# A change to a kernel

A Trainium2 kernel in raw Bass. Each change is traced through the code before it is run; then its result is given, and at the end why.

## The inputs

From the reference program:

~~~python
D_MODEL = 1024
BATCH = 1
SEQ = 256
DEPTH = 1
CONV_CH = D_MODEL // 2
CONV_K = 31
CONV_GROUPS = 8
POOL_CH = D_MODEL // 2
POOL_WINDOWS = (2, 4, 8, 16)
N_POOL_GROUPS = len(POOL_WINDOWS)
POOL_GROUP_CH = POOL_CH // N_POOL_GROUPS
POOL_GROUP_OUT = D_MODEL // N_POOL_GROUPS
N_BRANCH = 2
COL_A_VAL = CONV_CH
COL_A_GATE = 2 * CONV_CH
COL_POOL = 2 * CONV_CH + POOL_CH
COL_GATE_A = COL_POOL + D_MODEL
IN_COLS = COL_POOL + N_BRANCH * D_MODEL
D_FF = ((8 * D_MODEL // 3 + 127) // 128) * 128
FFN_K = 3
ALPHA = (2.0 * DEPTH) ** 0.25
BETA = (8.0 * DEPTH) ** -0.25
LN_EPS = 1e-5
N_MOD = 6
DEPTH_2 = 2
N_MIXERS = 3
GDN_DK = 128
GDN_DV = 128
GDN_HEADS = D_MODEL // GDN_DK
GDN_CONV = 4
GDN_CHUNK = 64
GDN_QK = GDN_HEADS * GDN_DK
GDN_V = GDN_HEADS * GDN_DV
GDN_IN = 2 * GDN_QK + 2 * GDN_V + 2 * GDN_HEADS
MOBA_DH = 128
MOBA_HEADS = D_MODEL // MOBA_DH
MOBA_BLOCK = 256
MOBA_TOPK = 3
MOBA_QBLOCK = 16
ROPE_THETA = 500000.0
ROPE_DIMS = MOBA_DH // 4
RET_DK = 256
def setup_inputs(seed=0):
    out = dict(first_inputs(seed))
    for name, value in second_inputs(seed + 1).items():
        if name != "x":
            out[name + "_2"] = value
    return out
def setup_inputs(seed=0):
    import zlib
    import numpy as np
    out = dict(_drawn_inputs(seed))
    spreads = {}
    factors = {'b_ada': 8.0,
     'b_dw_a': 8.0,
     'ln_a_g': 8.0,
     'ln_a_b': 49.013,
     'pool_scale': 8.0,
     'b_dw_f': 8.0,
     'a_norm_g_2': 22.712}
    for name, (base, spread) in spreads.items():
        noise = np.random.default_rng([zlib.crc32(name.encode()), seed]).standard_normal(out[name].shape)
        drawn = base * np.exp(spread * noise) if base else spread * noise
        out[name] = jnp.asarray(drawn.astype(out[name].dtype))
    for name, factor in factors.items():
        out[name] = (out[name] * factor).astype(out[name].dtype)
    return out
~~~

## The kernel

This version passes the check below. Parts that the changes do not touch are left out, as marked.

~~~python
from contextlib import ExitStack
import numpy as np
import concourse.bass as bass
from concourse import mybir
F = mybir.dt.float32
FR = mybir.dt.float32r
ALU = mybir.AluOpType
ACT = mybir.ActivationFunctionType
AX = mybir.AxisListType
P = 128
S = 256
D = 1024
NC = D // P
# ... lines 14 to 41 left out
DELTA_TILES = [*range(8, 24), *range(8)]
DELTA_AT = {23: ("low", 0), 0: ("blk", 0), 1: ("low", 1), 2: ("blk", 1), 3: ("inv", 0), 4: ("tm", 0), 5: ("inv", 1),
            6: ("tm", 1)}
def stream_plan():
# ... lines 46 to 69 left out
    plan, rows = [], [("ada", n) for n in range(16, 48)]
# ... lines 71 to 87 left out
class Ring:
    def __init__(self, first):
        self.n, self.out = 0, dict(first)
    def take(self, out_by):
        b = self.n % 4
        self.n += 1
        was, self.out[b] = self.out.get(b), out_by
        return b, was
def delta_order(do):
# ... lines 97 to 105 left out
    def tile(n, *between):
        for half in (0, 1):
            do["tile"](n, half)
            if len(between) > half and between[half]:
                for what in between[half]:
                    what()
    def then(name, *a):
        return lambda: do[name](*a)
    for n in range(8):
# ... lines 115 to 135 stand in the diff
        elif k == 3:
            do["kback"](1)
            do["lowT"](0)
        elif k == 4:
            do["kk"](1)
# ... lines 141 to 150 stand in the diff
    tile(12, [step], [step])
    do["turnT"](1)
    tile(13, [step], [step, then("vturn", 0), then("vturn", 2)])
    tile(14, [step], [step, then("solve", 0)])
    tile(15, [step, then("state", 0)], [step])
# ... lines 156 to 176 stand in the diff
    do["gturn"](3)
    for k in range(5, 8):
        do["gout"](k)
SHARED = {"first_norm": ("xbn", "xmv", "xrs", "xstat", "xn_v", "xT_v"), "first_act": ("silu_c", "xsd", "xn_a", "xT_a"),
          "pool": ("win_sum", "win", "pool_edge", "pool_rest", "mean_pool", "pooled"),
          "softmax": ("smax", "sneg", "psum", "prob"), "rotary": ("rope", "roped"),
          "softplus": ("soft", "gg", "gcum", "nbeg"),
# ... lines 184 to 197 left out
    def up(self, name, key=0):
        chain = SEM_OF.get(name, name)
        n = self.count[chain] = self.count.get(chain, 0) + 1
        if self.counting:
            assert (name, key) not in self.place, (name, key)
            self.place[name, key] = n
        assert self.place[name, key] == n, (name, key)
        return self.sem(name), 1
    def at(self, name, key=0):
        return self.sem(name), 1 if self.counting else self.place[name, key]
# ... lines 208 to 212 left out
    def wait_ge(self, sem, value):
        if self.passed.get(sem.name, 0) < value:
            self.passed[sem.name] = value
            self.g.wait_ge(sem, value)
class Counting:
    def wait_ge(self, sem, value):
        return self
    def then_inc(self, sem, value):
        return self
    def matmul(self, *a, **k):
        return self
    transpose = activation = tensor_tensor = tensor_scalar = scalar_tensor_tensor = tensor_copy = matmul
    tensor_reduce = reciprocal = stream_shuffle = tensor_tensor_reduce = memset = dma_start = bn_stats = bn_aggr = matmul
def program(nc, wts, head, vecs, csts, xtok, xT, low_dram, inv_dram, out):
    with ExitStack() as ctx:
# ... lines 228 to 237 left out
        ones = sb("ones", [P, 3, P])
# ... lines 239 to 243 left out
        xa = sb("xa", [P, NC, S])
        h = sb("h", [P, NC, S])
        hh = sb("hh", [P, NC, S], FR)
        hl = sb("hl", [P, NC, S], FR)
        B = [sb(f"B{i}", [P, NC, S]) for i in range(6)]
# ... lines 249 to 254 left out
        sm = sb("sm", [P, 256])
        blk = sb("blk", [64, 2, 256])
        bank = [ctx.enter_context(nc.psum_tensor(f"ps{i}", [P, 512], F)) for i in range(8)]
        def V(name, i=0, n=1):
            return vec[:, VOFF[name] + i:VOFF[name] + i + n]
        def C(name, a=0, b=None):
            n = dict(CST)[name]
            return cst[:, COFF[name] + a:COFF[name] + (n if b is None else b)]
        ident, b_ada, c_col = first[:, 0:P], first[:, P:P + 48], first[:, P + 48:P + 56]
        marks = Marks(sem)
        up, at = marks.up, marks.at
# ... lines 266 to 271 left out
        s_blk = [sem(f"s_blk{q}") for q in range(2)]
# ... lines 273 to 290 left out
        def veccol(name, i=0):
            return lambda k: V(name, 8 * i + k)
        def smv(o, n=2):
            return sm[:, o:o + 8 * n].rearrange("p (c n) -> p c n", c=n)
        cv = B[0]
        up_pad = B[1][:, :, :].rearrange("p c s -> p (c s)")[:, 0:4 * 272].rearrange("p (g s) -> p g s", g=4)
        win = [B[i][:, 0:5, :].rearrange("p c s -> p (c s)")[:, 0:1088].rearrange("p (g s) -> p g s", g=4)
# ... lines 298 to 304 stand in the diff
        lt = Z[:, 3072:5120].rearrange("p (g i s) -> p g i s", g=4, i=4)
        aT = Z[:, 0:2048].rearrange("p (g i s) -> p g i s", g=4, i=4)
        kd = Z[:, 5120:6144].rearrange("p (g i s) -> p g i s", g=2, i=4)
        tm, tT, rv, vn = groups(B[0]), groups(B[1]), groups(h), groups(vb)
        ktm, og = tT, tT
        lm = crow[:, :].rearrange("p (c i s) -> p c i s", c=2, i=4)
        qsq = crow[:, :].rearrange("p (u i s) -> p u i s", u=2, i=2)
        kss, krn, qss, mo, ocf = (smv(o) for o in (176, 192, 208, 224, 240))
        blk_low = ev[0:64, 0:2, :]
        bm = [[x[:, q, :].rearrange("p (i j) -> p i j", i=16) for x in (blk_low, blk)] for q in range(2)]
        def blocks(v, lv, side):
            return v.rearrange("p i (b h m) -> p i b h m", h=2, m=1 << lv)[:, :, :, side, :]
# ... lines 317 to 322 stand in the diff
        ss = lt
        pm = ev[:, :, :].rearrange("p a b -> p (a b)").rearrange("p (g i s) -> p g i s", g=2, i=4)
        qq, kk_, sw = B[2], B[3], B[4]
# ... lines 326 to 337 left out
        def sync(g, s):
# ... lines 339 to 341 left out
            for i in range(len(PLAN)):
# ... lines 343 to 346 left out
                elif i == 40:
                    g.dma_start(xa[:, :, :], xT).then_inc(s_x, 16)
# ... lines 349 to 355 left out
                if PLAN[i][0] == "gdn" and PLAN[i][1] in DELTA_AT:
# ... lines 357 to 364 left out
                    elif what == "blk":
                        s.wait_ge(s_low[q], 128)
                        g.dma_start(blk_low[:, q, :], low_dram[q].rearrange("n b i j -> (n b) (i j)")).then_inc(s_blk[q], 16)
                    elif what == "inv":
                        s.wait_ge(*at("inv", (q, 15)))
# ... lines 370 to 394 left out
        def tensor(g, s):
# ... lines 396 to 399 left out
            def three(o, wh, wl, xh, xl, first, last, flip=False):
                for n, (a, b) in enumerate(((wh, xh), (wh, xl), (wl, xh))):
                    l, r = (b, a) if flip else (a, b)
                    m = g.matmul(o, l, r, start=first and n == 0, stop=last and n == 2, skip_group_check=True)
                return m
            def norm(nid, y, made, nch, one, sq, bm, bv, warm=True):
                for k in range(nch):
                    s.wait_ge(*made(k))
                    m = g.matmul(bank[bm][:, 0:S], ones[:, one, :], y[:, k, :], start=k == 0, stop=k == nch - 1,
                                 skip_group_check=True)
# ... lines 410 to 412 left out
                for k in range(nch):
# ... lines 414 to 419 left out
                    m = g.matmul(bank[bv][:, 0:S], ones[:, one, :], sq[:, k, :], start=k == 0, stop=k == nch - 1,
                                 skip_group_check=True)
# ... lines 422 to 424 left out
            def tile(kind, n, b, h_of, free=None):
                j = UNIT[kind, n]
                wh, wl = slot(j)
                if free:
                    s.wait_ge(*free)
                s.wait_ge(*at("lo", j))
                for k in range(8):
                    s.wait_ge(*at("hl", (h_of, k)))
                    m = three(bank[b][:, 0:S], wh[:, k * P:k * P + P], wl[:, k * P:k * P + P], hh[:, k, :], hl[:, k, :],
                              k == 0, k == 7)
                m.then_inc(*up("unit", j))
            def first_tiles(units, banks, h_of, frees=()):
                for f in frees:
                    s.wait_ge(*f)
                for k in range(8):
                    s.wait_ge(*at("hl", (h_of, k)))
                    for (kind, n), b in zip(units, banks):
                        j = UNIT[kind, n]
                        wh, wl = slot(j)
                        s.wait_ge(*at("lo", j))
                        m = three(bank[b][:, 0:S], wh[:, k * P:k * P + P], wl[:, k * P:k * P + P], hh[:, k, :],
                                  hl[:, k, :], k == 0, k == 7)
                        if k == 7:
                            m.then_inc(*up("unit", j))
            def rows_in(kind, k, b0, xh, xl, made, first, last, frees=()):
                j = UNIT[kind, k]
                wh, wl = slot(j)
# ... lines 452 to 482 left out
            def conv(i):
                for t in range(4):
                    s.wait_ge(*at("diag", (i, t)))
                    s.wait_ge(*at("ya", t))
                    g.matmul(acc(0, t), cv[:, 4 + (n_diag[0] % 8) // 2, (n_diag[0] % 2) * P:(n_diag[0] % 2) * P + P],
                             ypad[:, t, 2 + i:2 + i + S], start=i == PE_TAPS[0] and t % 2 == 0, stop=i == 30,
                             skip_group_check=True).then_inc(*up("conv", (i, t)))
# ... lines 490 to 499 left out
            for n in range(8):
                if n == 2:
                    j = UNIT["pool", 0]
                    wh, wl = slot(j)
# ... lines 504 to 524 left out
            def ffn(kup, kdown, h_of, free0):
# ... lines 526 to 535 left out
                    if j >= 2:
                        down(j - 2)
                down(FF - 2)
# ... lines 539 to 545 stand in the diff
                return b
            def four(b, left, right):
                for i in range(4):
                    m = g.matmul(bank[b][:, i * P:i * P + P], left(i), right(i), start=i == 0, stop=True,
                                 skip_group_check=True)
# ... lines 551 to 554 left out
                return m
            def z(k):
                j = UNIT["gz", k]
# ... lines 558 to 566 stand in the diff
                                  hh[:, k, c * P:c * P + P], hl[:, k, c * P:c * P + P], k == 0, k == 7, flip=True)
                m.then_inc(*up("unit", j))
            def ba():
# ... lines 570 to 586 stand in the diff
                    m = g.matmul(bank[b][:, i * P:i * P + P], gg[:, c, hd:hd + 1].to_broadcast([P, P]), C("tri"),
                                 start=i == 0, stop=True, skip_group_check=True)
                m.then_inc(*up("rows", (c, q)))
# ... lines 590 to 603 stand in the diff
            def kturn(q):
                for c in range(2):
                    b = take_bank("ktm", (c, q))
                    s.wait_ge(*at("ksilu", 4 * q + 3))
                    four_turned(b, lambda i: kb[:, 4 * q + i, c * P:c * P + P]).then_inc(*up("kturn_mm", (c, q)))
# ... lines 609 to 613 left out
            def kk(q):
                for c in range(2):
# ... lines 616 to 618 left out
                    four(b, lambda i: kb[:, 4 * q + i, sl], lambda i: kb[:, 4 * q + i, sl]).then_inc(*up("kk", (c, q)))
# ... lines 620 to 627 left out
            def turnT(q):
                for c in range(2):
                    b = take_bank("turnT", (c, q))
                    s.wait_ge(s_tm[q], 256)
                    four_turned(b, lambda i: tm[:, 2 * c + q, i, :]).then_inc(*up("turnT_mm", (c, q)))
            def level_p(lv, r):
# ... lines 634 to 638 left out
                four(b, lambda i: lt[:, r, i, :], lambda i: tm[:, r, i, :]).then_inc(*up("P_mm", (lv, r)))
# ... lines 640 to 649 left out
            def vturn(r):
# ... lines 651 to 653 left out
                four_turned(b, lambda i: vb[:, 4 * q + i, c * P:c * P + P]).then_inc(*up("rv_mm", r))
            def solve(r):
# ... lines 656 to 659 left out
            def state(q):
# ... lines 661 to 664 left out
            def carry(q):
                b = take_bank("r1", q)
                s.wait_ge(*at("state", q))
                four(b, lambda i: kb[:, 4 * q + i, P:2 * P], lambda i: ss[:, q, i, :]).then_inc(*up("carry_mm", q))
            def qk(u):
                b = take_bank("attn", u)
                s.wait_ge(*at("qsilu", 2 * u + 1))
                for n in range(4):
                    hd, sl = 2 * u + n % 2, slice(n // 2 * P, n // 2 * P + P)
# ... lines 674 to 685 stand in the diff
                x = two(aT, u)
# ... lines 687 to 692 stand in the diff
                for n in (2, 3):
                    hd = 2 * u + n % 2
                    g.matmul(bank[b][:, n * P:n * P + P], qdec[:, hd, :], ss[:, q, hd % 4, :], start=n == 2, stop=False,
                             skip_group_check=True)
                s.wait_ge(*at("attnT", u))
# ... lines 698 to 703 left out
                m.then_inc(*up("o_mm", u))
            def gturn(u):
                b, x = take_bank("gl", u), two(og, u)
                s.wait_ge(*at("gated", u))
                for n in range(4):
                    m = g.transpose(bank[b][:, n * P:n * P + P], x[:, n % 2, n // 2, :], ident)
                m.then_inc(*up("gturn_mm", u))
# ... lines 711 to 720 stand in the diff
            def after(nid, made):
                norm(nid, xa, made, 8, 0, B[0], 4, 5)
            after("x3", lambda k: at("res", ("x3", k - k % 2)))
            ffn("w130", "w20", "x3", at("hl", ("x3", 0)))
            after("x4", lambda k: at("res", ("x4", k - k % 2)))
            first_tiles([("qkv", 0), ("qkv", 1), ("qkv", 2)], R3, "x4", [at("hl", ("x4", 0))])
# ... lines 727 to 737 left out
            def scores(hd):
# ... lines 739 to 742 left out
                g.matmul(bank[b][:, P:P + S], qq[:, hd, P:2 * P], kk_[:, hd, :], start=False, stop=True,
                         skip_group_check=True).then_inc(*up("scores", hd))
            for k in range(8):
                j = UNIT["vt", k]
                wh, wl = slot(j)
# ... lines 748 to 761 left out
            def apply(hd):
# ... lines 763 to 766 left out
                g.matmul(bank[b][:, 0:S], vv[:, 0, hd * P:hd * P + P], pT3[:, hd % 4, 0:S], start=True, stop=False,
                         skip_group_check=True)
                g.matmul(bank[b][:, P:S], vv[:, 1, hd * P:hd * P + P], pT3[:, hd % 4, 2 * P:3 * P], start=False, stop=True,
                         skip_group_check=True).then_inc(*up("applied", hd))
# ... lines 771 to 792 left out
        def scalar(g, s):
# ... lines 794 to 811 left out
            def norm_high(nid, yc, gain, bias, waits=()):
                for w in waits:
                    s.wait_ge(*w)
                for k in range(8):
                    s.wait_ge(*at("scaled", (nid, k - k % 2)))
                    g.activation(hh[:, k, :], yc[:, k, :], ACT.Identity, scale=gain(k),
                                 bias=bias(k)).then_inc(*up("hh", (nid, k)))
            def norm_out(nid, nch, yc, gain, bias, o):
                for k in range(1, nch, 2):
                    s.wait_ge(*at("scaled", (nid, k - 1)))
                    g.activation(o[:, k, :], yc[:, k, :], ACT.Identity, scale=gain(k),
                                 bias=bias(k)).then_inc(*up("n_a", (nid, k)))
# ... lines 824 to 842 left out
            for k in range(8):
                s.wait_ge(*at("mod", ("sh1", k)))
                s.wait_ge(*(at("xT_v", k // 2) if k // 2 % 2 else at("xT_a", k // 2)))
                g.activation(hh[:, k, :], xh[:, k, :], ACT.Identity, scale=modcol("sc1")(k),
                             bias=modcol("sh1")(k)).then_inc(*up("hh", ("h1", k)))
                g.activation(h[:, k, :], xh[:, k, :], ACT.Identity, scale=modcol("sc1")(k),
                             bias=modcol("sh1")(k)).then_inc(*up("h_f", k))
# ... lines 850 to 925 left out
            def ffn(kup, kdown, conv):
                for j in range(FF):
                    for half in (0, 1):
# ... lines 929 to 934 left out
                        if conv:
                            g.activation(e, p, ACT.Identity, scale=V("w_dw_f", n * 3 + 2),
                                         bias=V("b_dw_f", n)).then_inc(*up("tap2", t))
# ... lines 938 to 940 left out
                        else:
                            g.activation(e, p, ACT.Copy if half else ACT.Silu).then_inc(*up("ff_out", (kup, t)))
# ... lines 943 to 945 left out
                    g.activation(fh[:, j % 4, :], ev[:, (2 * j) % 4, :], ACT.Copy).then_inc(*up("f_hi", (kup, j)))
# ... lines 947 to 957 left out
            core_bank = Ring({})
            def take_bank():
                return core_bank.take(None)[0]
            def z(k):
                high(UNIT["gz", k] + AHEAD)
                if k == 0:
# ... lines 964 to 982 stand in the diff
                    hd = 4 * q + i
                    g.activation(gr[:, c, hd, :], bank[b][:, i * P:i * P + P], ACT.Identity, scale=-1.0,
                                 bias=gcol[:, c, hd:hd + 1]).then_inc(*up("gr", (c, q, i)))
                if c == 0:
                    s.wait_ge(*at("gr", (c, q, 3)))
                    g.activation(kdec[:, 0, 4 * q:4 * q + 4], gr[:, c, 4 * q:4 * q + 4, P - 1], ACT.Copy,
                                 scale=-1.0).then_inc(*up("rows_out", (c, q)))
                else:
                    g.activation(qdec[:, 4 * q:4 * q + 4, :].rearrange("p a b -> p (a b)"), bank[b][:, :],
                                 ACT.Copy).then_inc(*up("rows_out", (c, q)))
            def decays():
                s.wait_ge(*at("gcum"))
                g.activation(egc, gcol, ACT.Exp).then_inc(*up("egc"))
                s.wait_ge(*at("capped", (0, 1)))
                g.activation(kdec[:, 0, :], kdec[:, 0, :], ACT.Exp).then_inc(*up("kdec"))
                for q in range(2):
                    for c in range(2):
                        v = gr[:, c, 4 * q:4 * q + 4, :]
                        s.wait_ge(*at("capped", (c, q)))
                        g.activation(v, v, ACT.Exp).then_inc(*up("decay", (c, q)))
                for q in range(2):
                    v = qdec[:, 4 * q:4 * q + 4, :]
                    s.wait_ge(*at("rows_out", (1, q)))
                    g.activation(v, v, ACT.Exp).then_inc(*up("qdec_e", q))
            def silu(n):
                dst = (kb, vb, qb)[n // 8][:, n % 8, :]
                s.wait_ge(*at("conv4", n))
                g.activation(dst, dst, ACT.Silu).then_inc(*up(("ksilu", "vsilu", "qsilu")[n // 8], n % 8))
            def gdn_tile(n, half):
                t = DELTA_TILES[n]
                if half == 0:
                    high(UNIT["gdn", t] + AHEAD)
                    return
# ... lines 1016 to 1022 stand in the diff
                    b = take_bank()
                    s.wait_ge(*at("kturn_mm", (c, q)))
                    g.activation(rv[:, 2 * c + q], quad(b), ACT.Square).then_inc(*up("ksq", (c, q)))
                v = kss[:, :, 4 * q:4 * q + 4]
                s.wait_ge(*at("kss", (1, q)))
                g.activation(krn[:, :, 4 * q:4 * q + 4], v, ACT.Sqrt, bias=eps[:, 1:2]).then_inc(*up("ksd", q))
            def kback(q):
# ... lines 1030 to 1035 left out
                for c in range(2):
                    b = take_bank()
                    s.wait_ge(*at("kback_mm", (c, q)))
                    g.activation(kb[:, 4 * q:4 * q + 4, c * P:c * P + P], quad(b), ACT.Copy).then_inc(*up("kback", (c, q)))
# ... lines 1040 to 1042 left out
            def lowT(q):
                for c in range(2):
                    b = take_bank()
                    s.wait_ge(*at("lowT_mm", (c, q)))
                    g.activation(lt[:, 2 * c + q], quad(b), ACT.Copy).then_inc(*up("lowT", (c, q)))
            def turnT(q):
                for c in range(2):
                    b = take_bank()
                    s.wait_ge(*at("turnT_mm", (c, q)))
                    g.activation(tT[:, 2 * c + q], quad(b), ACT.Copy).then_inc(*up("turnT", (c, q)))
# ... lines 1053 to 1058 left out
            def vturn(r):
# ... lines 1060 to 1062 left out
                for i in range(4):
                    hd = 4 * q + i
                    g.activation(rv[:, r, i, :], bank[b][:, i * P:i * P + P], ACT.Copy,
                                 scale=beta[:, c, hd:hd + 1]).then_inc(*up("rv", (r, i) if i < 3 else r))
            def one_bank(*a):
                take_bank()
            def state(q):
                b = take_bank()
                s.wait_ge(*at("state_mm", q))
                g.activation(ss[:, q], quad(b), ACT.Copy).then_inc(*up("state", q))
            def qk(u):
                take_bank()
                s.wait_ge(*at("lowT_mm", (1, 1)))
                s.wait_ge(s_low[1], 128)
                s.wait_ge(*at("qsilu", 2 * u + 1))
# ... lines 1078 to 1097 stand in the diff
                s.wait_ge(*at("gturn_mm", u))
                if u == 2:
                    s.wait_ge(*at("unit", UNIT["gdn", DELTA_TILES[-1]]))
                g.activation(x[:, 2 * u:2 * u + 2, :].rearrange("p a b -> p (a b)"), bank[b][:, :], ACT.Copy,
                             scale=V("a_norm_g")).then_inc(*up("gh", u))
            def gout(k):
# ... lines 1104 to 1110 stand in the diff
            def after(nid, gain, bias, i, parts=True):
                table(ACT.Sqrt)
                norm(nid, B[0], B[1], 5, 8)
                if parts:
                    norm_high(nid, B[1], veccol(gain, i), veccol(bias, i))
# ... lines 1116 to 1120 left out
            for n in range(16):
                high(UNIT["qkv", n] + AHEAD)
                s.wait_ge(*at("unit", UNIT["qkv", n]))
                dst = qq[:, n, :] if n < 8 else kk_[:, n - 8, :]
                g.activation(dst, bank[4 + n % 4][:, 0:S], ACT.Copy).then_inc(*up("qk_out", n))
# ... lines 1126 to 1139 left out
            for b in (0, 1):
                g.activation(vv[:, 0, b * 512:b * 512 + 512], bank[b][:, :], ACT.Copy).then_inc(*up("v_a", b))
# ... lines 1142 to 1146 left out
            def turned(hd):
# ... lines 1148 to 1153 left out
                g.activation(pT3[:, hd % 4, :], bank[b][:, 0:3 * P], ACT.Copy).then_inc(*up("probT", hd))
# ... lines 1155 to 1177 left out
        def vector(g, s):
# ... lines 1179 to 1283 left out
                g.tensor_tensor(hl[:, k, :], h[:, k, :], hh[:, k, :].bitcast(F), ALU.subtract).then_inc(*up("hl", ("h1", k)))
# ... lines 1285 to 1305 left out
            def window(lev):
                src, dst, sh = win[(lev - 1) % 2] if lev else up_pad, win[lev % 2], 1 << lev
# ... lines 1308 to 1397 left out
            def ffn(kup, kdown, conv):
                for j in range(FF):
                    for half in (0, 1):
# ... lines 1401 to 1403 left out
                        if conv:
                            s.wait_ge(*at("tap2", t))
                            g.scalar_tensor_tensor(out=e[:, 1:], in0=p[:, 0:S - 1], scalar=V("w_dw_f", n * 3 + 1),
                                                   in1=e[:, 1:], op0=ALU.mult, op1=ALU.add).then_inc(*up("tap1", t))
                            s.wait_ge(*at("tap1", t))
                            g.scalar_tensor_tensor(out=e[:, 2:], in0=p[:, 0:S - 2], scalar=V("w_dw_f", n * 3),
                                                   in1=e[:, 2:], op0=ALU.mult, op1=ALU.add).then_inc(*up("ff_conv", (kup, t)))
# ... lines 1411 to 1424 left out
            residual_gated("x2", 0, ("down", FF - 1), modcol("g2"), "g2", 1)
            center("x2", xa, 8, B[0], B[1], 4)
            root("x2")
            norm_parts("x2", B[1], veccol("ln2_g"), veccol("ln2_b"), xa)
            core_bank = Ring({})
            def take_bank():
# ... lines 1431 to 1457 stand in the diff
            def decays():
                s.wait_ge(*at("egc"))
                g.scalar_tensor_tensor(out=nbeg, in0=egc, scalar=-1.0, in1=beta, op0=ALU.mult,
                                       op1=ALU.mult).then_inc(*up("nbeg"))
            def gdn_tile(n, half):
                t = DELTA_TILES[n]
# ... lines 1464 to 1470 stand in the diff
                    m = g.scalar_tensor_tensor(out=dst[:, d:], in0=bank[b][:, 0:S - d], scalar=V("a_conv", t * 4 + i),
                                               in1=dst[:, d:], op0=ALU.mult, op1=ALU.add)
                    m.then_inc(*(up("conv4", n) if i == 0 else up("conv4_t", (n, i))))
                    if i:
                        s.wait_ge(*at("conv4_t", (n, i)))
            def kturn(q):
                banks = [take_bank(), take_bank()]
                for c in range(2):
                    s.wait_ge(*at("ksq", (c, q)))
                    g.tensor_reduce(kss[:, c, 4 * q:4 * q + 4], rv[:, 2 * c + q], AX.X, ALU.add).then_inc(*up("kss", (c, q)))
                v = krn[:, :, 4 * q:4 * q + 4]
                s.wait_ge(*at("ksd", q))
                g.reciprocal(v, v).then_inc(*up("krn", q))
# ... lines 1484 to 1491 left out
            def kk(q):
                for c in range(2):
# ... lines 1494 to 1499 left out
                    for i in range(4):
                        hd = 4 * q + i
                        m = g.scalar_tensor_tensor(out=lm[:, c, i, :], in0=bank[b][:, i * P:i * P + P],
                                                   scalar=beta[:, c, hd:hd + 1], in1=gr[:, c, hd, :], op0=ALU.mult,
                                                   op1=ALU.mult)
                    m.then_inc(*up("low", (c, q)))
# ... lines 1506 to 1516 stand in the diff
                    g.tensor_tensor(v, a[:, j + 1:16, j:j + 1].to_broadcast([64, n, j + 1]),
                                    x[:, j:j + 1, 0:j + 1].to_broadcast([64, n, j + 1]), ALU.mult).then_inc(*up("inv", (q, j, "v")))
                    s.wait_ge(*at("inv", (q, j, "v")))
                    g.tensor_tensor(x[:, j + 1:16, 0:j + 1], x[:, j + 1:16, 0:j + 1], v,
                                    ALU.subtract).then_inc(*up("inv", (q, j + 1)))
# ... lines 1522 to 1547 left out
            def solve(r):
# ... lines 1549 to 1552 left out
            def carry(q):
# ... lines 1554 to 1563 left out
            def qk(u):
                b, hs = take_bank(), slice(2 * u, 2 * u + 2)
                s.wait_ge(*at("qk", u))
                g.tensor_tensor(two(aT, u), by_two(b), gr[:, :, hs, :], ALU.mult).then_inc(*up("attn", u))
                v = qdec[:, hs, :]
# ... lines 1569 to 1601 stand in the diff
                s.wait_ge(*at("gh", u))
                g.scalar_tensor_tensor(out=xl[:, v, :].rearrange("p a b -> p (a b)"), in0=bank[b][:, :],
                                       scalar=V("a_norm_g"), in1=xh[:, v, :].rearrange("p a b -> p (a b)").bitcast(F),
                                       op0=ALU.mult, op1=ALU.subtract).then_inc(*up("gl", u))
            def gout(k):
# ... lines 1607 to 1613 stand in the diff
            def after(nid, kind, gain, bias, i, parts=True, b0=0):
                residual(nid, kind, b0)
                center(nid, xa, 8, B[0], B[1], 4)
                root(nid)
                if parts:
                    norm_parts(nid, B[1], veccol(gain, i), veccol(bias, i), xa)
# ... lines 1620 to 1624 left out
            def rope(dst, n):
                x, y, two = dst[0:32, n:n + 2, :], sw[0:32, n:n + 2, :], [32, 2, S]
                i = n // 2 + (4 if dst is kk_ else 0)
                s.wait_ge(*at("qk_out", n + 1 + (8 if dst is kk_ else 0)))
                g.stream_shuffle(y, x, [(p + 16) % 32 for p in range(32)]).then_inc(*up("rope", (i, 0)))
                s.wait_ge(*at("rope", (i, 0)))
                g.tensor_tensor(y, y, C("sin")[0:32, :].unsqueeze(1).to_broadcast(two), ALU.mult).then_inc(*up("rope", (i, 1)))
                g.tensor_tensor(x, x, C("cos")[0:32, :].unsqueeze(1).to_broadcast(two), ALU.mult).then_inc(*up("rope", (i, 2)))
                s.wait_ge(*at("rope", (i, 2)))
                g.tensor_tensor(x, x, y, ALU.add).then_inc(*up("roped", i))
# ... lines 1635 to 1696 left out
        for engine in (sync, gpsimd, scalar, tensor, vector):
# ... lines 1698 to 1716 left out
def _constants():
    i = np.arange(P)
    tri = (i[:, None] <= i[None, :]).astype(np.float32)
# ... lines 1720 to 1796 left out
~~~

## The check

Each version is built for the chip and then run in the instruction-level simulator with its race detector on. The run must end, and the outputs must be finite and agree with the reference within bounds. A version can fail by a data race, a semaphore race, a deadlock, NaN or inf, wrong values, a read of memory that it has not written, or a refusal by the build. The simulator fills memory that was never written with NaN and refuses most reads of bytes that still belong to an earlier tile.

## Change 1, to the kernel above

~~~diff
--- before.py
+++ after.py
@@ -115,21 +115,25 @@
         tile(n)
         if n == 2:
             do["ba"]()
+        elif n == 3:
+            do["soft"](0)
         elif n == 4:
+            do["soft"](1)
+        elif n == 5:
             do["gsum"]()
+        elif n == 6:
             do["rows"](0, 0)
+        elif n == 7:
             do["rows"](0, 1)
-        elif n == 5:
-            do["rows"](1, 0)
-            do["rows"](1, 1)
-        elif n == 6:
             do["kturn"](0)
     for k in range(8):
         do["z"](k)
         if k == 0:
+            do["rows"](1, 0)
+            do["rows"](1, 1)
             do["decays"]()
+        elif k == 1:
             do["kback"](0)
-        elif k == 1:
             do["kturn"](1)
         elif k == 2:
             do["kk"](0)
@@ -141,10 +145,11 @@
         elif k == 5:
             do["lowT"](1)
         elif k == 6:
-            do["inv"](0)
+            do["inv"](0, 0, 15)
     tile(8)
-    do["inv"](1)
+    do["inv"](1, 0, 6)
     tile(9)
+    do["inv"](1, 6, 15)
     tile(10)
     do["turnT"](0)
     tile(11, [step], [step])
@@ -156,21 +161,21 @@
     tile(16, [step, then("carry", 0)], [step, then("vturn", 1), then("vturn", 3)])
     tile(17, [step], [then("solve", 2)])
     tile(18, [], [then("solve", 1)])
-    tile(19, [then("qk", 0)], [then("attnT", 0), then("state", 1)])
-    tile(20, [then("o", 0), then("carry", 1)], [then("gate", 0)])
-    tile(21, [then("qk", 1), then("solve", 3)], [then("attnT", 1), then("gturn", 0)])
-    tile(22, [then("o", 1)], [then("gate", 1)])
-    tile(23, [then("qk", 2), then("gturn", 1)], [then("attnT", 2)])
+    tile(19, [then("qk", 0)], [then("state", 1)])
+    tile(20, [then("attnT", 0), then("carry", 1)], [then("qk", 1)])
+    tile(21, [then("o", 0), then("solve", 3)], [then("attnT", 1)])
+    tile(22, [then("o", 1)], [then("gate", 0, 1)])
+    tile(23, [then("qk", 2)], [then("gturn", 0), then("gturn", 1), then("attnT", 2)])
     do["last"]()
+    do["gout"](0)
+    do["qk"](3)
     do["o"](2)
-    do["gout"](0)
-    do["gate"](2)
-    do["qk"](3)
     do["gout"](1)
     do["attnT"](3)
-    do["gturn"](2)
+    do["gate"](2)
     do["gout"](2)
     do["o"](3)
+    do["gturn"](2)
     do["gate"](3)
     do["gout"](3)
     do["gout"](4)
@@ -298,7 +303,7 @@
                for i in (2, 3)]
         yh, yl = hh[:, 4:8, :], hl[:, 4:8, :]
         qb, kb, vb = B[2], B[3], B[4]
-        pba = bank[7][:, 0:32].rearrange("p (c n) -> p c n", c=2)
+        pba = bank[3][:, 0:32].rearrange("p (c n) -> p c n", c=2)
         beta, gg, gcol, nbeg, ex, ax, rl, egc, kdec = (smv(o) for o in (0, 16, 32, 48, 96, 112, 128, 144, 160))
         gr = Z[:, 0:2048].rearrange("p (c n s) -> p c n s", c=2, n=8)
         qdec = Z[:, 2048:3072].rearrange("p (n s) -> p n s", n=8)
@@ -317,6 +322,8 @@
         def two(t, u):
             q, i = u // 2, u % 2 * 2
             return t.rearrange("p (c q) i s -> p c q i s", c=2)[:, :, q, i:i + 2, :]
+        def tile_bank(n):
+            return n % 3 if n < 8 else 4 + n % 3
         def by_two(b):
             return bank[b][:, :].rearrange("p (c i s) -> p c i s", c=2, i=2)
         zt = B[5][:, :, :].rearrange("p a b -> p (a b)").rearrange("p (c n) -> p c n", c=2)
@@ -539,7 +546,7 @@
                 down(FF - 1)
             ffn("up", "down", "h2", at("hl", ("h2", 0)))
             norm("x2", xa, lambda k: at("res", ("x2", k)), 8, 0, B[0], 4, 5)
-            core_bank = Ring({b: ("hl", ("x2", 0)) for b in range(4)})
+            core_bank = Ring({0: ("conv4", 6), 1: ("conv4", 7), 2: ("conv4", 5), 3: ("gcum", 0)})
             def take_bank(*out_by):
                 b, was = core_bank.take(out_by)
                 s.wait_ge(*at(*was))
@@ -558,9 +565,7 @@
                 wh, wl = slot(j)
                 s.wait_ge(*at("lo", j))
                 if k == 0:
-                    for n in (5, 6, 7):
-                        s.wait_ge(*at("conv4", n))
-                    s.wait_ge(*at("gcum"))
+                    s.wait_ge(*at("rows_out", (0, 1)))
                 for c in range(2):
                     for n in range(2):
                         m = three(bank[4 + 2 * c + n][:, :], wh[:, n * 512:n * 512 + 512], wl[:, n * 512:n * 512 + 512],
@@ -570,17 +575,17 @@
                 for c in range(2):
                     for k in range(8):
                         s.wait_ge(*at("hl", ("x2", k)))
-                        m = g.matmul(bank[7][:, c * 16:c * 16 + 16], xa[:, k, c * P:c * P + P], V("w_ba", k * 16, 16),
+                        m = g.matmul(bank[3][:, c * 16:c * 16 + 16], xa[:, k, c * P:c * P + P], V("w_ba", k * 16, 16),
                                      start=c == 0 and k == 0, stop=k == 7, skip_group_check=True)
                 m.then_inc(*up("ba"))
             def gsum():
                 s.wait_ge(*at("gg"))
                 for c in range(2):
-                    m = g.matmul(bank[7][:, c * 8:c * 8 + 8], C("tri"), gg[:, c, :], start=c == 0, stop=True,
+                    m = g.matmul(bank[3][:, c * 8:c * 8 + 8], C("tri"), gg[:, c, :], start=c == 0, stop=True,
                                  skip_group_check=True)
                 m.then_inc(*up("gsum"))
             def rows(c, q):
-                b = take_bank("rows_out", (c, q))
+                b = take_bank("rows_out", (c, q)) if c else 6 + q
                 s.wait_ge(*at("gcum"))
                 for i in range(4):
                     hd = 4 * q + i
@@ -590,14 +595,14 @@
             def gdn_tile(n, half):
                 if n < 3:
                     if (n, half) == (0, 0):
-                        first_tiles([("gdn", t) for t in DELTA_TILES[:3]], (4, 5, 6), "x2", [at("hl", ("x2", 0))])
+                        first_tiles([("gdn", t) for t in DELTA_TILES[:3]], (0, 1, 2), "x2", [at("hl", ("x2", 0))])
                     return
                 j = UNIT["gdn", DELTA_TILES[n]]
                 wh, wl = slot(j)
                 s.wait_ge(*(at("z", n % 3) if n in (8, 9, 10) else at("conv4", n - 3)))
                 s.wait_ge(*at("lo", j))
                 for k in range(4 * half, 4 * half + 4):
-                    m = three(bank[4 + n % 3][:, 0:S], wh[:, k * P:k * P + P], wl[:, k * P:k * P + P], hh[:, k, :],
+                    m = three(bank[tile_bank(n)][:, 0:S], wh[:, k * P:k * P + P], wl[:, k * P:k * P + P], hh[:, k, :],
                               hl[:, k, :], k == 0, k == 7)
                 if half:
                     m.then_inc(*up("unit", j))
@@ -674,12 +679,6 @@
                     m = g.matmul(bank[b][:, n * P:n * P + P], qb[:, hd, sl], kb[:, hd, sl], start=n == 0, stop=True,
                                  skip_group_check=True)
                 m.then_inc(*up("qk", u))
-                b = take_bank("qss", u)
-                s.wait_ge(*at("qsq", u))
-                for n in range(4):
-                    m = g.matmul(bank[b][:, n:n + 1], qsq[:, u % 2, n % 2, n // 2 * P:n // 2 * P + P], ones[:, 2, 0:1],
-                                 start=n == 0, stop=True, skip_group_check=True)
-                m.then_inc(*up("qss_mm", u))
             def attnT(u):
                 b = take_bank("attnT", u)
                 s.wait_ge(*at("attn", u))
@@ -687,6 +686,14 @@
                 for n in range(4):
                     m = g.transpose(bank[b][:, n * P:n * P + P], x[:, n // 2, n % 2, :], ident)
                 m.then_inc(*up("attnT_mm", u))
+                b = take_bank("qss", 3) if u == 3 else 7
+                if u < 3:
+                    s.wait_ge(*(at("qss", u - 1) if u else at("z", 3)))
+                s.wait_ge(*at("qsq", u))
+                for n in range(4):
+                    m = g.matmul(bank[b][:, n:n + 1], qsq[:, u % 2, n % 2, n // 2 * P:n // 2 * P + P], ones[:, 2, 0:1],
+                                 start=n == 0, stop=True, skip_group_check=True)
+                m.then_inc(*up("qss_mm", u))
             def o(u):
                 b, q = take_bank("gated", u), u // 2
                 s.wait_ge(*at("qdec", u))
@@ -711,10 +718,10 @@
             def gout(k):
                 xh, xl = (fh, fl) if k < 4 else (hh, hl)
                 rows_in("gout", k, 4, xh[:, k, :], xl[:, k, :], at("gl", k // 2), k == 0, k == 7,
-                        [at("conv4", n) for n in (21, 22, 23)] + [at("z", 3)] if k == 0 else [])
+                        [at("conv4", n) for n in (21, 22, 23)] + [at("qss", 2)] if k == 0 else [])
             def nothing(*a):
                 pass
-            delta_order({"z": z, "ba": ba, "gsum": gsum, "rows": rows, "decays": nothing, "tile": gdn_tile, "kturn": kturn,
+            delta_order({"z": z, "ba": ba, "soft": nothing, "gsum": gsum, "rows": rows, "decays": nothing, "tile": gdn_tile, "kturn": kturn,
                          "kback": kback, "kk": kk, "lowT": lowT, "inv": nothing, "turnT": turnT, "level_p": level_p, "level_t": level_t, "vturn": vturn,
                          "solve": solve, "state": state, "carry": carry, "last": nothing, "qk": qk, "attnT": attnT, "o": o,
                          "gate": nothing, "gturn": gturn, "gout": gout})
@@ -964,19 +971,21 @@
                     silu(7)
                 if k == 7:
                     s.wait_ge(*at("unit", UNIT["gz", 7]))
-                    for b in range(4):
+                    for b in (2, 0, 1, 3):
                         g.activation(zt[:, b // 2, b % 2 * 512:b % 2 * 512 + 512], bank[4 + b][:, :],
                                      ACT.Silu).then_inc(*up("z", b))
-            def ba():
-                s.wait_ge(*at("ba"))
-                g.activation(beta, pba[:, :, 0:8], ACT.Sigmoid).then_inc(*up("beta"))
-                g.activation(sm[:, 80:88], V("a_log", 0, 8), ACT.Exp).then_inc(*up("softe", 1))
-                s.wait_ge(*at("soft", 2))
-                g.activation(ex, ex, ACT.Exp).then_inc(*up("softe", 0))
-                s.wait_ge(*at("softe", 0))
-                g.activation(ex, ex, ACT.Ln, bias=1.0).then_inc(*up("softe", 2))
+            def soft(i):
+                if i == 0:
+                    s.wait_ge(*at("ba"))
+                    g.activation(beta, pba[:, :, 0:8], ACT.Sigmoid).then_inc(*up("beta"))
+                    g.activation(sm[:, 80:88], V("a_log", 0, 8), ACT.Exp).then_inc(*up("softe", 1))
+                    s.wait_ge(*at("soft", 2))
+                    g.activation(ex, ex, ACT.Exp).then_inc(*up("softe", 0))
+                else:
+                    s.wait_ge(*at("softe", 0))
+                    g.activation(ex, ex, ACT.Ln, bias=1.0).then_inc(*up("softe", 2))
             def rows(c, q):
-                b = take_bank()
+                b = take_bank() if c else 6 + q
                 s.wait_ge(*at("rows", (c, q)))
                 s.wait_ge(*at("gcum"))
                 for i in range(4):
@@ -1016,7 +1025,7 @@
                 if n not in (0, 8):
                     silu(n - 1)
                 s.wait_ge(*at("unit", UNIT["gdn", t]))
-                g.activation((kb, vb, qb)[n // 8][:, n % 8, :], bank[4 + n % 3][:, 0:S], ACT.Copy,
+                g.activation((kb, vb, qb)[n // 8][:, n % 8, :], bank[tile_bank(n)][:, 0:S], ACT.Copy,
                              scale=V("a_conv", t * 4 + 3)).then_inc(*up("conv4_0", n))
             def kturn(q):
                 for c in range(2):
@@ -1078,20 +1087,22 @@
                 if u > 1:
                     s.wait_ge(*at("qss_mm", u - 2))
                 g.activation(qsq[:, u % 2], qb[:, 2 * u:2 * u + 2, :], ACT.Square).then_inc(*up("qsq", u))
-                take_bank()
             def attnT(u):
                 b = take_bank()
                 s.wait_ge(*at("attnT_mm", u))
                 g.activation(two(aT, u), by_two(b), ACT.Copy).then_inc(*up("attnT", u))
+                if u == 3:
+                    take_bank()
             o_bank = {}
             def o(u):
                 o_bank[u] = take_bank()
-            def gate(u):
-                s.wait_ge(*at("o_mm", u))
-                g.activation(two(tm, u), by_two(o_bank[u]), ACT.Square).then_inc(*up("osq", u))
-                v = mo[:, :, 2 * u:2 * u + 2]
-                s.wait_ge(*at("orms", u))
-                g.activation(v, v, ACT.Sqrt).then_inc(*up("osd", u))
+            def gate(*us):
+                for u in us:
+                    s.wait_ge(*at("o_mm", u))
+                    g.activation(two(tm, u), by_two(o_bank[u]), ACT.Square).then_inc(*up("osq", u))
+                v = mo[:, :, 2 * us[0]:2 * us[-1] + 2]
+                s.wait_ge(*at("orms", us[-1]))
+                g.activation(v, v, ACT.Sqrt).then_inc(*up("osd", us[-1]))
             def gturn(u):
                 x = (fh, hh)[u // 2]
                 b = take_bank()
@@ -1104,7 +1115,7 @@
                 high(UNIT["gout", k] + AHEAD)
             def nothing(*a):
                 pass
-            delta_order({"z": z, "ba": ba, "gsum": nothing, "rows": rows, "decays": decays, "tile": gdn_tile, "kturn": kturn,
+            delta_order({"z": z, "ba": nothing, "soft": soft, "gsum": nothing, "rows": rows, "decays": decays, "tile": gdn_tile, "kturn": kturn,
                          "kback": kback, "kk": kk, "lowT": lowT, "inv": nothing, "turnT": turnT, "level_p": level_p, "level_t": level_t, "vturn": vturn,
                          "solve": one_bank, "state": state, "carry": one_bank, "last": lambda: silu(23), "qk": qk,
                          "attnT": attnT, "o": o, "gate": gate, "gturn": gturn, "gout": gout})
@@ -1431,27 +1442,30 @@
                 return core_bank.take(None)[0]
             def z(k):
                 low(UNIT["gz", k] + AHEAD)
-            def ba():
-                s.wait_ge(*at("beta"))
-                g.tensor_tensor(ax, pba[:, :, 8:16], V("dt", 0, 8).unsqueeze(1).to_broadcast([P, 2, 8]),
-                                ALU.add).then_inc(*up("soft", 0))
-                s.wait_ge(*at("soft", 0))
-                g.tensor_scalar(rl, ax, 0.0, None, ALU.max).then_inc(*up("soft", 1))
-                s.wait_ge(*at("soft", 1))
-                g.scalar_tensor_tensor(out=ex, in0=rl, scalar=-2.0, in1=ax, op0=ALU.mult,
-                                       op1=ALU.add).then_inc(*up("soft", 2))
-                s.wait_ge(*at("softe", 2))
-                g.tensor_tensor(ex, ex, rl, ALU.add).then_inc(*up("soft", 3))
-                s.wait_ge(*at("soft", 3))
-                g.scalar_tensor_tensor(out=gg, in0=ex, scalar=-1.0,
-                                       in1=sm[:, 80:88].unsqueeze(1).to_broadcast([P, 2, 8]), op0=ALU.mult,
-                                       op1=ALU.mult).then_inc(*up("gg"))
+            def soft(i):
+                if i == 0:
+                    s.wait_ge(*at("beta"))
+                    g.tensor_tensor(ax, pba[:, :, 8:16], V("dt", 0, 8).unsqueeze(1).to_broadcast([P, 2, 8]),
+                                    ALU.add).then_inc(*up("soft", 0))
+                    s.wait_ge(*at("soft", 0))
+                    g.tensor_scalar(rl, ax, 0.0, None, ALU.max).then_inc(*up("soft", 1))
+                    s.wait_ge(*at("soft", 1))
+                    g.scalar_tensor_tensor(out=ex, in0=rl, scalar=-2.0, in1=ax, op0=ALU.mult,
+                                           op1=ALU.add).then_inc(*up("soft", 2))
+                else:
+                    s.wait_ge(*at("softe", 2))
+                    g.tensor_tensor(ex, ex, rl, ALU.add).then_inc(*up("soft", 3))
+                    s.wait_ge(*at("soft", 3))
+                    g.scalar_tensor_tensor(out=gg, in0=ex, scalar=-1.0,
+                                           in1=sm[:, 80:88].unsqueeze(1).to_broadcast([P, 2, 8]), op0=ALU.mult,
+                                           op1=ALU.mult).then_inc(*up("gg"))
             def gsum():
                 s.wait_ge(*at("beta"))
                 s.wait_ge(*at("gsum"))
-                g.tensor_copy(gcol, bank[7][:, 0:16].rearrange("p (c n) -> p c n", c=2)).then_inc(*up("gcum"))
+                g.tensor_copy(gcol, bank[3][:, 0:16].rearrange("p (c n) -> p c n", c=2)).then_inc(*up("gcum"))
             def rows(c, q):
-                take_bank()
+                if c:
+                    take_bank()
                 v = gr[:, c, 4 * q:4 * q + 4, :]
                 s.wait_ge(*at("rows_out", (c, q)))
                 g.tensor_tensor(v, v, C("caus").unsqueeze(1).to_broadcast([P, 4, P]), ALU.min).then_inc(*up("capped", (c, q)))
@@ -1464,7 +1478,7 @@
                 if half == 0:
                     low(UNIT["gdn", t] + AHEAD)
                     return
-                dst, b = (kb, vb, qb)[n // 8][:, n % 8, :], 4 + n % 3
+                dst, b = (kb, vb, qb)[n // 8][:, n % 8, :], tile_bank(n)
                 s.wait_ge(*at("conv4_0", n))
                 for i in (2, 1, 0):
                     d = 3 - i
@@ -1506,11 +1520,12 @@
             def lowT(q):
                 take_bank()
                 take_bank()
-            def inv(q):
+            def inv(q, j0, j1):
                 a, x = bm[q]
-                g.tensor_copy(x, C("eye16")[0:64, :].rearrange("p (i j) -> p i j", i=16)).then_inc(*up("inv", (q, 0)))
-                s.wait_ge(s_blk[q], 16)
-                for j in range(15):
+                if j0 == 0:
+                    g.tensor_copy(x, C("eye16")[0:64, :].rearrange("p (i j) -> p i j", i=16)).then_inc(*up("inv", (q, 0)))
+                    s.wait_ge(s_blk[q], 16)
+                for j in range(j0, j1):
                     n = 15 - j
                     v = ev[0:64, 2, 0:n * (j + 1)].rearrange("p (i j) -> p i j", i=n)
                     s.wait_ge(*at("inv", (q, j)))
@@ -1569,33 +1584,36 @@
                 s.wait_ge(*at("qdec_e", u // 2))
                 s.wait_ge(*at("qsilu", 2 * u + 1))
                 g.tensor_tensor(v, v, qb[:, hs, P:2 * P], ALU.mult).then_inc(*up("qdec", u))
-                b = take_bank()
+            def attnT(u):
+                take_bank()
+                b, hs = take_bank() if u == 3 else 7, slice(2 * u, 2 * u + 2)
                 s.wait_ge(*at("qss_mm", u))
                 g.tensor_scalar(qss[:, :, hs], bank[b][:, 0:4].rearrange("p (c n) -> p c n", c=2), P * NORM_EPS,
                                 P * NORM_EPS * NORM_EPS, ALU.mult, ALU.add).then_inc(*up("qss", u))
-            def attnT(u):
-                take_bank()
             o_bank = {}
             def o(u):
                 o_bank[u] = take_bank()
-            def gate(u):
-                hs, b = slice(2 * u, 2 * u + 2), o_bank[u]
-                s.wait_ge(*at("osq", u))
-                g.tensor_reduce(mo[:, :, hs], two(tm, u), AX.X, ALU.add).then_inc(*up("oss", u))
-                s.wait_ge(*at("oss", u))
-                s.wait_ge(*at("qss", u))
-                g.scalar_tensor_tensor(out=mo[:, :, hs], in0=mo[:, :, hs], scalar=1.0 / P, in1=qss[:, :, hs], op0=ALU.mult,
-                                       op1=ALU.add).then_inc(*up("orms", u))
-                s.wait_ge(*at("osd", u))
-                g.reciprocal(ocf[:, :, hs], mo[:, :, hs]).then_inc(*up("ocf", u))
-                s.wait_ge(*at("ocf", u))
+            def gate(*us):
+                for u in us:
+                    hs = slice(2 * u, 2 * u + 2)
+                    s.wait_ge(*at("osq", u))
+                    g.tensor_reduce(mo[:, :, hs], two(tm, u), AX.X, ALU.add).then_inc(*up("oss", u))
+                    s.wait_ge(*at("oss", u))
+                    s.wait_ge(*at("qss", u))
+                    g.scalar_tensor_tensor(out=mo[:, :, hs], in0=mo[:, :, hs], scalar=1.0 / P, in1=qss[:, :, hs],
+                                           op0=ALU.mult, op1=ALU.add).then_inc(*up("orms", u))
+                hs = slice(2 * us[0], 2 * us[-1] + 2)
+                s.wait_ge(*at("osd", us[-1]))
+                g.reciprocal(ocf[:, :, hs], mo[:, :, hs]).then_inc(*up("ocf", us[-1]))
+                s.wait_ge(*at("ocf", us[-1]))
                 s.wait_ge(*at("z", 3))
-                for n in range(4):
-                    c, hd = n // 2, 2 * u + n % 2
-                    m = g.scalar_tensor_tensor(out=two(og, u)[:, c, n % 2, :], in0=bank[b][:, n * P:n * P + P],
-                                               scalar=ocf[:, c, hd:hd + 1], in1=zt[:, c, hd * P:hd * P + P],
-                                               op0=ALU.mult, op1=ALU.mult)
-                m.then_inc(*up("gated", u))
+                for u in us:
+                    for n in range(4):
+                        c, hd = n // 2, 2 * u + n % 2
+                        m = g.scalar_tensor_tensor(out=two(og, u)[:, c, n % 2, :], in0=bank[o_bank[u]][:, n * P:n * P + P],
+                                                   scalar=ocf[:, c, hd:hd + 1], in1=zt[:, c, hd * P:hd * P + P],
+                                                   op0=ALU.mult, op1=ALU.mult)
+                    m.then_inc(*up("gated", u))
             def gturn(u):
                 xh, xl = ((fh, fl), (hh, hl))[u // 2]
                 b, v = take_bank(), slice(2 * u, 2 * u + 2)
@@ -1607,7 +1625,7 @@
                 low(UNIT["gout", k] + AHEAD)
             def nothing(*a):
                 pass
-            delta_order({"z": z, "ba": ba, "gsum": gsum, "rows": rows, "decays": decays, "tile": gdn_tile, "kturn": kturn,
+            delta_order({"z": z, "ba": nothing, "soft": soft, "gsum": gsum, "rows": rows, "decays": decays, "tile": gdn_tile, "kturn": kturn,
                          "kback": kback, "kk": kk, "lowT": lowT, "inv": inv, "turnT": turnT, "level_p": level_p, "level_t": level_t, "vturn": one_bank,
                          "solve": solve, "state": one_bank, "carry": carry, "last": nothing, "qk": qk, "attnT": attnT, "o": o,
                          "gate": gate, "gturn": gturn, "gout": gout})
~~~

### Trace

1. Hunks in order.
- `delta_order`: `soft` is split off `ba`; `rows`, `kturn`, `kback` move; `inv` takes a range; tiles 19 to 23 and the tail are reordered.
- `pba` goes from bank 7 to bank 3; `tile_bank` is added (banks 0 to 2 for n < 8, then 4 to 6).
- Tensor: new ring releases, z(0) waits, `rows(0,q)` on bank 6+q, and `qss` moved into `attnT` (bank 7 for u < 3, ring for u = 3).
- `gout` waits on `qss 2`.
- Scalar and vector: matching banks, z order 2,0,1,3, split `soft`, `gate(*us)`, split `inv`.

2. First tiles. `first_tiles(..., (0, 1, 2), "x2", [at("hl", ("x2", 0))])` keeps the wait that the ring put on banks 0 to 3. Tile 3 uses bank 0 after conv4 0, tile 5 uses bank 2 after conv4 2, and tile 7 uses bank 1 after conv4 4. Each conv4 is the vector's last read of that bank. Closed.

3. Bank 3. `ba` waits `hl` x2. The scalar reads beta; the vector's `soft(0)` waits `beta` before reading `pba`, so the two readers do not meet in the bank. `gsum` waits `gg`, later than `soft 0` on the vector. `gcum` waits `gsum`. Closed by those waits.

4. Can the `soft` split lock? Scalar after tile 3: beta, then a wait on `soft 2`. Vector after tile 3: beta, soft 0, 1, 2. Scalar after tile 4: the Ln, `softe 2`; vector after tile 4 waits for it, then `gg`. Tensor `gsum` comes after tile 5. No engine waits for its own later work. The `softe` order 1,0,2 and the `soft`, `gg`, `gcum` order are unchanged.

5. Ring start: `Ring({0: ("conv4", 6), 1: ("conv4", 7), 2: ("conv4", 5), 3: ("gcum", 0)})`. Tile 6 has bank 0, 7 has bank 1, 5 has bank 2. Takes: kturn(0) 0,1 after tile 7; rows(1,0) 2; rows(1,1) 3; kback(0) 0,1; kturn(1) 2,3; kk(0) 0,1. Scalar and vector also take for `rows` only if c. Counts agree on three engines. `up("gcum")` has key 0, so the lookup exists.

6. z(0) writes banks 4 to 7 and for these banks waits only `rows_out (0,1)`. Bank 6 is read by gr(0,0,i), bank 7 by gr(0,1,i). The scalar does `s.wait_ge(*at("gr", (c, q, 3)))` before `rows_out`, so both banks are drained. Tiles 5 to 7 no longer sit there. Banks 4 and 5 held the x2 norm, finished before `hl`. The dropped conv4 waits are not needed.

7. After z: tile 8 is bank 6 with `z 2`, tile 9 bank 4 with `z 0`, tile 10 bank 5 with `z 1`; `n % 3` gives 2, 0, 1, in the new order. Tile 11 is bank 6 after conv4 8. `z 3` is still last, so waiting on it covers all four.

8. Decays: rows(1,q) on the vector precede its decays, which wait `egc`; scalar decays issue `egc` before waiting on `capped`. No cycle. kturn(1) needs ksilu 7, which the scalar gives in z(0).

9. qk(1) sits in tile 20's second slot and needs qsilu 3, the silu of tile 19. Scalar `gdn_tile(20, 1)` runs `silu(n - 1)` first, and `tile` calls the between list after it. qk(2) in tile 23's first slot needs silu(21), done in tile 22. qk(3) needs silu(23), done by `last`. All precede.

10. Ring from tile 19: qk0, state1, attnT0, carry1, qk1, o0, solve3, attnT1, o1, qk2, gturn0, gturn1, attnT2, qk3, o2, attnT3, qss3, o3, gturn2, gturn3. Does a take wait for a later release? qk2 reuses o0's bank and waits `gated 0`; attnT2 reuses o1's and waits `gated 1`. gate(0,1) stands in tile 22, after both o's. o2 waits `gl 0`, o3 waits `attn 3`, gturn2 waits `gated 2` after gate(2). All earlier. attnT(3) makes two takes on tensor, scalar and vector.

11. Bank 7 for `qss`: u = 0 waits `z 3`; u = 1, 2 wait `qss u-1`, the vector's read. gout(0), if it reaches bank 7, waits `qss 2`, and attnT(2) precedes it. qsq has two slots; scalar qk(2) waits `qss_mm 0`, issued in tile 20. Closed.

12. gate(0,1): the scalar squares both and then waits `orms 1`; the vector does osq 0, oss 0, orms 0, then u = 1. `orms 1` is counted after `orms 0` on one queue, so the Sqrt over `mo[:, :, 0:4]` sees both. `qss 0` and `qss 1` come in attnT(0), attnT(1). The vector's `gated` reads the o banks after `osd 1`, when both squares are done, so the two engines do not share a bank. `ocf` is waited before use as a scalar. `two(og, u)` for u = 0, 1 covers groups 0 and 2; solve(3) uses another group.

13. aT overlays gr in Z: offset c*1024 + hd*128 in both, so the product is in place on its own heads. Delaying attnT leaves that intact.

14. inv split: (1,0,6) makes key (1,6), and the second call starts by waiting on it. `ev[0:64, 2]` is scratch; vector tile 9 does not touch it. The sync queue waits `("inv", (1, 15))` at gdn tile 5, n = 21, and the vector now runs tile 9's `low(... + AHEAD)` before that. It would lock only if AHEAD reached about 12; tile 8 already had a margin of 13. AHEAD is in a left-out line. The printed lines show no cycle.

15. gout(0) before o(2): it needs `gl 0`, from gturn(0) in tile 23. gout(2) needs `gl 1`, gout(4) `gl 2` after gturn(2), gout(6) `gl 3`. All produced earlier. gturn(2) on the scalar still waits for the last gdn unit before it writes hh.

16. Weighing. Nothing found fails. The riskiest new access is z(0) overwriting banks 6 and 7 with one wait; the gr(c,q,3) wait before `rows_out` closes it. The residual doubt is the unseen AHEAD against the later inverse, a possible deadlock. The forecast is a pass.

Verdict before the run: it passes the check (chance of passing: 87 in 100).

### Result

The version passed the check. It also gave the right result on a Trainium2 chip.

## Why change 1 passed

A near version failed with a data race:

~~~text
PsumBankConflict: PSUM bank conflict (core 0): PE WRITE(ps3) and the earlier Activation READ(ps3) both use PSUM bank 3, partitions 0-31, and nothing orders them: the earlier instruction is Activation instruction #564 and engine PE is only synchronized with Activation instructions through #560.
Prior Instruction I-1992 : ACT Activation wait:S[s_rule_pe]>=70 out=[dt.float32@Z_set+256:[[6144, 128], [1024, 2], [1, 256]]] in=[dt.float32@ps3_set:[[512, 128], [1, 512]], 0, 1, 0] func=ActivationFunctionType.Copy  update:S[s_rule_act]++1
[cut]
~~~

From that version to this one:

~~~diff
--- before.py
+++ after.py
@@ -1092,5 +1092,6 @@
                 s.wait_ge(*at("attnT_mm", u))
                 g.activation(two(aT, u), by_two(b), ACT.Copy).then_inc(*up("attnT", u))
-                take_bank()
+                if u == 3:
+                    take_bank()
             o_bank = {}
             def o(u):
~~~

The easiest place to break is the bank ring. Tensor, scalar and vector each step their own `core_bank`, so a bank number agrees only while all three make the same takes. Change 1 moves the `qss` product into `attnT` and puts it on bank 7 except at u = 3: tensor has `take_bank("qss", 3) if u == 3 else 7`, vector `take_bank() if u == 3 else 7`. The scalar line that matches them is `if u == 3:` over `take_bank()`.

The near version took on scalar for every u. After `attnT(0)` scalar is one bank ahead. Its next read of a ring bank is the copy in `attnT(1)`; the message's `Z_set+256` with `[1024, 2], [1, 256]` is `two(aT, 1)`. Scalar reads ps3, so by this shift the transposes lay in ps2. The take after `attnT(1)` on tensor is `o(1)`, which gets ps3. The printed part of the message does not name the PE instruction; likely it is `o(1)`, whose take waits for `attn 1`, a vector mark, and whose first products precede `s.wait_ge(*at("attnT", u))`.

The deciding rule, two engines on one PSUM bank must be ordered, is in the message and in the Trainium skill's PSUM page; equal take counts are the code's own rule.

The trace in hindsight. Step 10 decided it: the ring from `qk0` to `gturn3` has 20 takes, with `qss` only at u = 3, and "attnT(3) makes two takes on tensor, scalar and vector" matches the code. The reuse pairs it names recount correctly. Step 16 ranked `z(0)` over banks 6 and 7 as riskiest; the near run broke in the ring instead. Step 14 rested on the left-out AHEAD; the pass settles that no deadlock arises. The group used by `solve(3)` in step 12 rested on left-out lines too.

To carry over. When a change makes one engine's take from a rotating bank ring conditional, count the takes per call on every engine that keeps its own copy of the ring.
